# A change to a kernel

A Trainium2 kernel in raw Bass. Each change is traced through the code before it is run; then its result is given, and at the end why.

## The inputs

From the reference program:

~~~python
D_MODEL = 1024
BATCH = 1
SEQ = 512
DEPTH = 2
HEAD_DIM = 64
ATTN_HQ = 8
ATTN_HKV = 2
ATTN_GROUP = ATTN_HQ // ATTN_HKV
WINDOW = 128
ATTN_BLOCK = 128
ROT_DIM = HEAD_DIM // 4
ROPE_THETA = 500000.0
DN_H = 4
DN_DK = 64
DN_DV = 64
DN_CONV = 4
DN_CHUNK = 64
CV_GROUPS = 4
CV_C = CV_GROUPS * HEAD_DIM
CV_K = 31
ATTN_QW = ATTN_HQ * HEAD_DIM
ATTN_KVW = ATTN_HKV * HEAD_DIM
DN_KW = DN_H * DN_DK
DN_VW = DN_H * DN_DV
D_MIX = ATTN_QW + DN_VW + CV_C
IN_SIZES = (ATTN_QW, ATTN_KVW, ATTN_KVW, DN_KW, DN_KW, DN_VW, DN_H, DN_H, DN_VW, 2 * CV_C)
N_IN = ATTN_QW + 2 * ATTN_KVW + 2 * DN_KW + 2 * DN_VW + 2 * DN_H + 2 * CV_C
D_FF = 2816
N_EXPERTS = 8
TOP_K = 2
D_FF_EXPERT = 1024
N_DENSE = (DEPTH + 1) // 2
N_MOE = DEPTH // 2
EPS = 1e-6
kernel_name = 'hymba_style_swa_deltanet_conformer_moe_adaln'
~~~

The reference program's inputs, by name, type and shape:

~~~text
x: float32 [1, 512, 1024]
c: float32 [1, 1024]
positions: int32 [1, 512]
ada_w: float32 [2, 2, 1024, 3072]
ada_b: float32 [2, 2, 3072]
norm_mix_g: float32 [2, 1024]
norm_ffn_g: float32 [2, 1024]
w_in: float32 [2, 1024, 2312]
attn_sinks: float32 [2, 8]
dn_conv_w: float32 [2, 4, 768]
dn_a_log: float32 [2, 4]
dn_dt_bias: float32 [2, 4]
dn_norm_g: float32 [2, 64]
cv_dw_w: float32 [2, 31, 256]
cv_dw_b: float32 [2, 256]
cv_ln_g: float32 [2, 256]
cv_ln_b: float32 [2, 256]
w_out: float32 [2, 1024, 1024]
ffn_w_gate: float32 [1, 1024, 2816]
ffn_w_up: float32 [1, 1024, 2816]
ffn_w_down: float32 [1, 2816, 1024]
router_w: float32 [1, 1024, 8]
router_b: float32 [1, 8]
moe_w_gate: float32 [1, 8, 1024, 1024]
moe_w_up: float32 [1, 8, 1024, 1024]
moe_w_down: float32 [1, 8, 1024, 1024]
final_norm_g: float32 [1024]
~~~

## The kernel

This version passes the check below. Parts that the changes do not touch are left out, as marked.

~~~python
import numpy as np
import concourse.bass as bass
from concourse import mybir
from contextlib import ExitStack
F32 = mybir.dt.float32
F32R = mybir.dt.float32r
I32 = mybir.dt.int32
ALU = mybir.AluOpType
ACT = mybir.ActivationFunctionType
AX = mybir.AxisListType
P = 128
D = 1024
S = 512
DC = D // P
DEPTH = 2
# ... lines 16 to 21 left out
CV_K = 31
D_FF = 2816
FC = D_FF // P
NE = 8
FE = 1024 // P
N_IN_TILES = 18
# ... lines 28 to 49 left out
T_IN = [0, 70 + 16]
T_OUT = [18, 70 + 16 + 18]
# ... lines 52 to 55 left out
NT = 24
NUN = NT // 2
RING = 12
PAIRS = NB * NT // 2
UNITS = [("g", 0, 0), ("g", 0, 4), ("u", 0, 0), ("u", 0, 4), ("g", 1, 0), ("g", 1, 4), ("u", 1, 0), ("u", 1, 4),
         ("d", 0, 0), ("d", 1, 0), ("d", 0, 4), ("d", 1, 4)]
KD = FC // 2
U_IN = [1, 1 + 9 + 4 + 22 + 4]
U_OUT = [1 + 9, U_IN[1] + 9]
# ... lines 65 to 68 left out
G_IN, G_GATE, G_FFN, G_END = 8, 12, 20, 48
ORDER = [DK, DK + 1, DQ, DQ + 1, DV, DV + 1, CB, CB + 1, CA, CA + 1, V0, K0, Q0, Q0 + 1, Q0 + 2, Q0 + 3, DZ, DZ + 1]
I_CB, I_CA, I_V, I_K, I_Q, I_DZ = 6, 8, 10, 11, 12, 16
# ... lines 72 to 146 left out
def trunk(nc, xT, consts, params, pos, ada, w8, w11, wm, outT):
    ctx = ExitStack()
    with ctx:
        def sb(name, shape, dt=F32, stack=ctx):
            return stack.enter_context(nc.sbuf_tensor(name, [P] + shape, dt))
        sems = {}
        def sem(name):
            if name not in sems:
                sems[name] = ctx.enter_context(nc.semaphore(name))
            return sems[name]
# ... lines 157 to 160 left out
            hhi = sb("hhi", [DC, S], F32R, stack=room)
# ... lines 162 to 164 left out
        hlo = sb("hlo", [DC, S], F32R)
        mod = sb("mod", [96])
# ... lines 167 to 170 left out
        rstd = sb("rstd", [S])
        cact = sb("cact", [DC])
        with ExitStack() as room:
            raw = sb("raw", [2, KD * P], stack=room)
            whi = sb("whi", [2, KD * P], F32R, stack=room)
            wlo = sb("wlo", [2, KD * P], F32R, stack=room)
            scr = sb("scr", [26 * 1024], stack=room)
# ... lines 178 to 230 left out
        adac = scr[:, 17 * 1024:18 * 1024].rearrange("p (j n) -> p j n", j=4)
        def adar(g):
            at = (5, 7, 9, 11, 19, 21, 23, 5)[g] if g < G_IN else 13 + 2 * (g % 2)
            return scr[:, at * 1024:(at + 2) * 1024]
        def ada_ring(g):
            return (0, 1, 2, 3, 6, 7, 8, 0)[g] if g < G_IN else g % 2
        def ada_landed(engine, g):
            if g < G_IN:
                engine.wait_ge(sem(f"landed{ada_ring(g)}"), 32 if g == 7 else 16)
            else:
                engine.wait_ge(sem(f"landed{ada_ring(g)}"), 16 * (2 - g % 2 + (g - G_IN) // 2) + 16)
# ... lines 242 to 245 left out
        ps = ctx.enter_context(nc.psum_tensor("ps", [P, 8, 512], F32))
        def C(name, rows=P):
            lo, hi = C_COLS[name]
            return cst[0:rows, lo:hi]
        def PR(name, n=0, w=1, rows=P):
            lo, _ = P_COLS[name]
            return par[0:rows, lo + n:lo + n + w]
# ... lines 253 to 264 left out
        def side(ap, n):
            return ap[:, n * S:(n + 1) * S]
# ... lines 267 to 271 left out
        ST = unit(11)[:, 0:7 * 128].rearrange("p (n a j) -> p n a j", n=7, a=2)
        EX = [side(unit(3 + a // 2), a % 2).rearrange("p (c k) -> p c k", c=2) for a in range(4)]
        PT = [side(unit(9 + a // 2), a % 2).rearrange("p (c k q) -> p c k q", c=2, k=2) for a in range(4)]
        OSQ, ORMS, YD = unit(5), unit(6), unit(12)
# ... lines 276 to 279 left out
        UT, CY, ZT = unit(22), unit(23), unit(24)
# ... lines 281 to 292 left out
        def tile_of(kind):
            if kind < K0:
                return QT[kind]
            return {K0: KT, V0: VT, CB: side(CY, 0), CB + 1: side(CY, 1), DZ: side(ZT, 0), DZ + 1: side(ZT, 1)}[kind]
        def conv_in(i):
            return VV[:, i - 4, :] if i >= 4 else QK[:, i // 2, i % 2, :]
        def by_pe(g):
# ... lines 300 to 306 stand in the diff
            def load_ada(g):
                if g == G_IN:
                    sp.wait_ge(sem("sincos"), 2)
                if g == 7:
                    sp.wait_ge(sem("ada_used"), 1)
                elif g >= G_IN + 2:
                    sp.wait_ge(sem("ada_acc"), summed(g - 2))
                sp.dma_start(adar(g), ada[g, :, :]).then_inc(sem(f"landed{ada_ring(g)}"), 16)
            def load_ada_half(g, half):
                if g == G_FFN:
                    sp.wait_ge(sem("ylo_ready"), 6)
                elif half == 0:
                    sp.wait_ge(sem("ada_hstep"), 7 * (g - 1 - G_FFN) + 4)
                else:
                    sp.wait_ge(sem("ada_acc"), summed(g - 1))
                sp.dma_start(adah[:, half, :], ada[g, :, half * 1024:half * 1024 + 1024])\
                    .then_inc(sem(f"landed{4 + half}"), 16)
            def load_tile(g):
                if g >= 2:
                    sp.wait_ge(sem("lo_ready"), g - 1)
                wide = T_DN0 <= g < T_DN0 + 16
                at = g if g < T_DN0 else g - 16
                for first in (T_IN[0], T_IN[1] - 16):
                    if first <= at < first + N_IN_TILES:
                        at = first + ORDER[at - first]
# ... lines 332 to 382 left out
            sp.wait_ge(sem("ylo_ready"), 6 * DEPTH)
# ... lines 384 to 456 left out
        def _(pe):
# ... lines 458 to 466 left out
                    ins.then_inc(sem("ada_used"), 1)
                    return
                pe.wait_ge(sem("ada_acc"), summed(g))
# ... lines 470 to 472 left out
                ins.then_inc(sem("ada_used"), 1)
            def square_sum(s, k):
                pe.wait_ge(sem("sq_ready"), 8 * s + k + 1)
                ins = pe.matmul(ps[:, 2, :], C("ones"), squares_of(s)[:, k, :], start=(k == 0), stop=(k == DC - 1))
                if k == DC - 1:
                    ins.then_inc(sem("ssum_ready"), 1)
# ... lines 479 to 486 left out
                    pe.wait_ge(sem("lo_ready"), g + 1)
# ... lines 488 to 496 left out
                    ins.then_inc(sem("tile_done"), 1)
            def first_pair(g, h_done):
                pe.wait_ge(sem("lo_ready"), g + 2)
# ... lines 500 to 508 left out
                            ins.then_inc(sem("tile_done"), 1)
            def tile(g, slot, b, rhs_hi, rhs_lo, k0, kn, start, stop, chunk=None):
                part(g, slot, b, rhs_hi, rhs_lo, k0, range(kn), True, True, chunk, start, stop)
            for layer in range(DEPTH):
# ... lines 513 to 629 left out
                def absorb():
                    pe.wait_ge(sem("uw_ready"), v)
                    for hd, m, cp, u, cr, pr in units():
                        at = hd // 2 * 8 + 4 * cp + m
# ... lines 634 to 636 left out
                def scan_step(n):
# ... lines 638 to 642 left out
                        pe.wait_ge(sem("state_ready"), 7 * layer + n)
# ... lines 644 to 658 left out
                    pe.wait_ge(sem("state_ready"), 7 * v)
# ... lines 660 to 675 left out
                                pe.wait_ge(sem("o_chunks"), 8 * layer + 2 * m + hp)
# ... lines 677 to 682 left out
                            of_chunk(hp, 0, 2 * m + 1).then_inc(sem("o_chunks"), 1)
                def output_sums():
                    pe.wait_ge(sem("o_read"), v)
# ... lines 686 to 688 left out
                def rotate(c):
                    pe.wait_ge(sem("tile_copied"), 6 * layer + (2 if c == 4 else c + 3))
                    pe.wait_ge(sem("vtok_ready"), v)
                    if c != 4:
                        pe.wait_ge(sem("roped"), 5 * layer + c + 1)
                    pe.matmul(ps[:, 6, :], C("rot"), KT if c == 4 else QT[c], start=True, stop=True)\
                        .then_inc(sem("rot_done"), 1)
# ... lines 696 to 701 left out
                middle = {2: [lambda: norm_sum(0)], 3: [lambda: norm_sum(1)], 4: [lambda: norm_sum(2), keys_in_tokens],
                          5: [lambda: norm_sum(3)], 6: [columns, lambda: exponents(0)], 7: [lambda: query_scale(1)],
                          14: [solve], 15: [absorb]}
                after = {5: [combine_rows], 6: [lambda: query_scale(0), lambda: exponents(1)], 7: [gram],
                         8: [lambda: values_in_tokens(0)]}
                for lv in range(1, 6):
                    middle.setdefault(I_INV + lv - 1, []).append(lambda lv=lv: inverse_x(lv))
# ... lines 709 to 721 stand in the diff
                        pe.wait_ge(sem("bank_free1"), U_IN[layer])
                        first_pair(T_IN[layer], 16 * layer)
                        gates_of_tokens()
                    elif t == 1:
                        pass
                    elif t in middle:
                        part(*args, range(0, 4), True, False)
                        for piece in middle[t]:
                            piece()
                        part(*args, range(4, 8), False, True)
                    else:
# ... lines 733 to 746 stand in the diff
                    ins.then_inc(sem("scores_done"), 1)
                def probs_turned(i):
# ... lines 749 to 756 left out
                    ins.then_inc(sem("pt_done"), 1)
                def attend(i):
# ... lines 759 to 765 stand in the diff
                        for kb in range(first, 2):
                            ins = pe.matmul(ps[:, 4, at:at + 64], PT[i % 4][:, c, kb, :],
                                            VTOK[:, n - 1 + kb, 64 * a:64 * a + 64], start=(kb == first), stop=(kb == 1))
                    ins.then_inc(sem("pv_done"), 1)
                def out_turned(n):
                    pe.wait_ge(sem("on_ready"), 4 * layer + n + 1)
                    if n:
                        pe.wait_ge(sem("ylo_ready"), LO_OF[layer][n - 1])
                    else:
                        pe.wait_ge(sem("state_ready"), 7 * v)
                    for c in range(4):
                        ins = pe.transpose(ps[:, 5, c * P:(c + 1) * P], ON[:, c * P:(c + 1) * P], C("ident"))
                    ins.then_inc(sem("ot_done"), 1)
                def conv_sum(src, waited, done):
                    pe.wait_ge(sem(waited), v)
# ... lines 781 to 828 stand in the diff
                if layer == 1:
                    summed_squares(3)
                else:
                    square_sum(s, DC - 1)
                if layer == 0:
                    for j in range(2):
                        pe.wait_ge(sem(f"bank_free{j}"), U_GU0)
                    first_pair(T_GU0, 8)
                    for i in range(1, FC):
                        for j in range(2):
                            pe.wait_ge(sem(f"bank_free{j}"), U_GU0 + i)
# ... lines 840 to 842 left out
                    for n in range(DC):
                        pe.wait_ge(sem(f"bank_free{n % 2}"), U_DN0 + n // 2)
# ... lines 845 to 943 left out
                    def out_turned(c):
                        pe.wait_ge(sem("final_norm"), c + 1)
                        for k in range(DC):
                            ins = pe.transpose(ps[:, 2 * c + k // 4, (k % 4) * P:(k % 4) * P + P],
                                               yg[:, c, 1, k * P:(k + 1) * P], C("ident"))
                        ins.then_inc(sem("out_turned"), 1)
# ... lines 950 to 959 left out
        def _(act):
            count = {}
            def mark(ins, name, n=1):
                count[name] = count.get(name, 0) + n
                ins.then_inc(sem(name), 1)
                act.wait_ge(sem(name), count[name])
            def split(g):
                slot = g % 2
                width = KD * P if T_DN0 <= g < T_DN0 + 16 else DC * P
                act.wait_ge(sem(f"tile_in{slot}"), 16 * (g // 2) + 16)
                if g >= 2:
                    act.wait_ge(sem("tile_done"), g - 1)
                act.activation(whi[:, slot, 0:width], raw[:, slot, 0:width], ACT.Copy).then_inc(sem("hi_ready"), 1)
            def square(s, k):
                act.activation(squares_of(s)[:, k, :], x[:, k, :], ACT.Square).then_inc(sem("sq_ready"), 1)
# ... lines 975 to 988 left out
            def residual_done(first, n):
                act.wait_ge(sem(f"bank_free{n % 2}"), first + n // 2 + 1)
# ... lines 991 to 1005 left out
            def high(q):
# ... lines 1007 to 1013 left out
            for layer in range(DEPTH):
                v = layer + 1
                shifted(2 * layer)
                def free(t):
                    return sem(f"bank_free{t % 2}")
# ... lines 1019 to 1028 left out
                    act.activation(LN8, ps[0:8, 6, :], ACT.Ln, bias=C("eps", 8)).then_inc(sem("ln_ready"), 1)
# ... lines 1030 to 1039 left out
                def decays(kind, out):
                    act.wait_ge(sem("spread_done"), 2 * layer + kind + 1)
                    for u in range(NU):
                        ins = act.activation(cmp(out)[:, u, :], two(2 + 2 * kind)[:, u, :], ACT.Exp,
                                             bias=colb[:, u % 4, u // 4:u // 4 + 1])
# ... lines 1045 to 1048 left out
                def values_scaled(par):
                    act.wait_ge(sem("vtok_done"), 2 * layer + par + 1)
                    for u in range(8 * par, 8 * par + 8):
                        ins = act.activation(VBKBG[:, u, 0:64], ps[:, 6, u % 8 * 64:u % 8 * 64 + 64], ACT.Copy,
                                             scale=cole[:, u % 4, 2, u // 4:u // 4 + 1])
                    ins.then_inc(sem("vb_ready"), 1)
                def x_out(lv):
# ... lines 1056 to 1060 left out
                    act.activation(cmp(XX), two(2), ACT.Copy).then_inc(sem("xs_ready"), 1)
                def solved():
                    act.wait_ge(sem("uw_done"), v)
                    act.activation(UW, four_banks(), ACT.Copy).then_inc(sem("uw_ready"), 1)
                def values_by_token():
                    act.wait_ge(sem("vt_done"), v)
                    act.activation(VTOK, ps[:, 6, :].rearrange("p (n d) -> p n d", n=4), ACT.Copy)\
                        .then_inc(sem("vtok_ready"), 1)
                def absorbed():
# ... lines 1070 to 1081 stand in the diff
                        x_out(t - I_INV + 1)
                        if t == 9:
                            values_scaled(1)
# ... lines 1085 to 1108 left out
                        act.wait_ge(sem("tile_done"), T_IN[layer] + t + 1)
# ... lines 1110 to 1121 left out
                def exps(i):
                    p, at = i // 4 % 2, i // 2 % 2 * 4 + i % 2 * 2
                    lo = P if i < 4 else 0
                    act.wait_ge(sem("mx_ready"), STEPS * layer + i + 1)
                    for c in range(2):
                        ins = act.activation(EX[i % 4][:, c, lo:256], EX[i % 4][:, c, lo:256], ACT.Exp,
                                             bias=negm[p][:, at + c:at + c + 1], accum_out=rsum[p][:, at + c:at + c + 1])
# ... lines 1129 to 1131 left out
                def turned(i):
# ... lines 1133 to 1136 left out
                    act.activation(PT[i % 4][:, :, lo:2, :],
                                   ps[:, 2 + i % 2, :].rearrange("p (c k q) -> p c k q", c=2, k=2)[:, :, lo:2, :],
                                   ACT.Copy).then_inc(sem("pt_ready"), 1)
                def attended(n):
                    act.wait_ge(sem("ot_done"), 4 * layer + n + 1)
# ... lines 1142 to 1190 stand in the diff
                rms(s)
                if layer == 0:
                    act.wait_ge(sem("mod_ready"), 5)
# ... lines 1194 to 1197 left out
                if layer == 0:
                    for i in range(FC):
                        split(T_GU0 + 2 * i + 2)
                        act.wait_ge(sem("tile_done"), T_GU0 + 2 * i + 1)
                        act.wait_ge(sem("bank_free1"), U_GU0 + i)
                        act.activation(sg[:], ps[:, 0, :], ACT.Silu).then_inc(sem("bank_free0"), 1)
                        split(T_GU0 + 2 * i + 3)
                        act.wait_ge(sem("bank_free1"), U_GU0 + i + 1)
                        act.activation(ghi[:, i:i + 1, :], gt[:].unsqueeze(1), ACT.Copy).then_inc(sem("ghi_ready"), 1)
# ... lines 1207 to 1274 left out
                        act.wait_ge(sem("out_turned"), c + 1)
# ... lines 1276 to 1296 left out
        def _(dve):
            count = {}
            here = [0]
            def link(ins):
                here[0] += 1
                ins.then_inc(sem("dve_step"), 1)
                dve.wait_ge(sem("dve_step"), here[0])
            def mark(ins, name):
                count[name] = count.get(name, 0) + 1
                ins.then_inc(sem(name), 1)
                dve.wait_ge(sem(name), count[name])
            def tt(out, a, b, op=ALU.mult):
                return dve.tensor_tensor(out, a, b, op)
            def stt(out, a, s, b, op0=ALU.mult, op1=ALU.add):
                return dve.scalar_tensor_tensor(out=out, in0=a, scalar=s, in1=b, op0=op0, op1=op1)
            def split(g):
                slot = g % 2
                width = KD * P if T_DN0 <= g < T_DN0 + 16 else DC * P
                dve.wait_ge(sem("hi_ready"), g + 1)
                dve.tensor_tensor(wlo[:, slot, 0:width], raw[:, slot, 0:width], whi[:, slot, 0:width].bitcast(F32),
                                  ALU.subtract).then_inc(sem("lo_ready"), 1)
# ... lines 1318 to 1331 left out
            def modulation(lo, hi, s0=0, s1=0):
                mark(tt(mod[:, lo:hi], ps[:, 7, lo:hi], PR("adab", lo, hi - lo), ALU.add), "mod_ready")
                if s1 > s0:
                    mark(stt(sclg[:, s0:s1, :], mod[:].rearrange("p (s t k) -> p s t k", s=4, t=3)[:, s0:s1, 1, :], 1.0,
                             PR("ng", DC * s0, DC * (s1 - s0)).rearrange("p (s k) -> p s k", s=s1 - s0), ALU.add, ALU.mult),
                         "mod_ready")
            def square_added(s, k):
                dve.wait_ge(sem("sq_ready"), 8 * s + k + 1)
                if k > 1:
                    dve.wait_ge(sem("sq_added"), 6 * (s - 2) + k - 1)
                sq = squares_of(s)
                tt(sq[:, k, :], sq[:, k, :], sq[:, k - 1, :], ALU.add).then_inc(sem("sq_added"), 1)
            def ada_first(g, w):
                if g >= 4:
                    dve.wait_ge(sem("ada_used"), {4: 1, 6: 2, 7: 5}.get(g, G_IN))
                return dve.tensor_scalar(adac[:, g % 4, :], w, cact[:, 0:1], None, ALU.mult)
            def ada_groups(gs):
                for g in gs:
                    ada_landed(dve, g)
                for k in range(DC):
                    for g in gs:
                        j = g % 4
                        w = adar(g)[:, k * 256:(k + 1) * 256]
                        if k == 0:
                            ins = ada_first(g, w)
                        else:
# ... lines 1358 to 1363 stand in the diff
                for k in range(4 * half, 4 * half + 4):
                    w = adah[:, half, (k - 4 * half) * 256:(k - 4 * half) * 256 + 256]
                    if k == 0:
                        dve.wait_ge(sem("ada_used"), g - 1)
# ... lines 1368 to 1371 left out
                    ins.then_inc(sem("ada_acc") if k == DC - 1 else sem("ada_hstep"), 1)
# ... lines 1373 to 1383 left out
            dve.wait_ge(sem("ada_used"), G_IN)
# ... lines 1385 to 1393 left out
            for layer in range(DEPTH):
# ... lines 1395 to 1412 left out
                    dve.wait_ge(sem("tile_done"), T_IN[layer] + t + 1)
                    o, src = conv_in(t), ps[:, t % 2, :]
                    if t == 0 and layer == 0:
                        dve.wait_ge(sem("ada_used"), G_IN)
# ... lines 1417 to 1462 left out
                    dve.wait_ge(sem("tile_done"), T_IN[layer] + t + 1)
# ... lines 1464 to 1466 left out
                def roped(c):
                    q = KT if c == 4 else QT[c]
                    at = 5 * layer + (1 if c == 4 else c + 2)
                    dve.wait_ge(sem("rot_done"), at)
                    link(tt(ROTT, ps[:, 6, :], sinb[:]))
                    link(tt(q, q, cosb[:]))
                    mark(tt(q, q, ROTT, ALU.add), "roped")
# ... lines 1474 to 1477 left out
                def taps(m):
                    for _ in range(min(m, len(tap_list))):
# ... lines 1480 to 1484 left out
                        else:
                            dve.wait_ge(sem(f"tap{n}"), CV_K * layer + d)
                            ins = stt(o[:, d:], src[:, :S - d], w, o[:, d:])
                        ins.then_inc(sem(f"tap{n}"), 1)
                def state(n):
                    dve.wait_ge(sem("scan_done"), 7 * layer + n + 1)
                    new = ps[:, 5:8:2, 256 + n % 2 * 64:320 + n % 2 * 64]
                    if n == 0:
                        mark(dve.tensor_copy(ST[:, 0], new), "state_ready")
                    else:
                        for hp in range(2):
                            ins = stt(ST[:, n, hp, :], ST[:, n - 1, hp, :], egl[:, hp * 8 + n:hp * 8 + n + 1], new[:, hp, :])
                        mark(ins, "state_ready")
                def queries_less_absorbed():
                    dve.wait_ge(sem("wk_done"), v)
                    dve.wait_ge(sem("np_ready"), v)
                    for hp in range(2):
                        q = side(QG, hp).rearrange("p (m c j) -> p c m j", m=4, c=2)
# ... lines 1503 to 1509 stand in the diff
                    if t >= 13:
                        roped((4, 0, 1, 2, 3)[t - 13])
                    if t < 6:
                        short_conv(t)
                    if I_INV <= t < I_INV + 5:
# ... lines 1515 to 1522 stand in the diff
                        rows_end()
                    if t == 7:
# ... lines 1525 to 1534 left out
                    if layer == 0 and t in (6, 9):
                        ada_groups((G_IN + (2 if t == 6 else 3),))
                    if 10 <= t < 15:
                        taps((3, 3, 3, 4, 6)[t - 10])
                    if t == 15:
# ... lines 1540 to 1555 stand in the diff
                    ex = EX[i % 4][:, :, lo:256]
                    dve.wait_ge(sem("scores_done"), STEPS * layer + i + 1)
# ... lines 1558 to 1567 left out
                def normed(n):
# ... lines 1569 to 1579 left out
                def attended(n):
                    dve.wait_ge(sem("yhi_ready"), LO_OF[layer][n])
                    tt(hlo[:, 0:4, n * P:(n + 1) * P], ps[:, 5, :].rearrange("p (c q) -> p c q", c=4),
# ... lines 1583 to 1646 stand in the diff
                inverse(s)
                scaled(s)
# ... lines 1649 to 1651 left out
                if layer == 0:
                    dve.wait_ge(sem("xs_cleared"), 16 * NB)
                    for i in range(FC):
# ... lines 1655 to 1657 left out
                        dve.wait_ge(sem("tile_done"), T_GU0 + 2 * i + 2)
                        dve.wait_ge(sem("bank_free0"), U_GU0 + i + 1)
                        dve.wait_ge(sem("glo_ready"), i + 1)
                        tt(gt[:], ps[:, 1, :], sg[:]).then_inc(sem("bank_free1"), 1)
                        dve.wait_ge(sem("ghi_ready"), i + 1)
                        tt(glo[:, i, :], gt[:], ghi[:, i, :].bitcast(F32), ALU.subtract).then_inc(sem("glo_ready"), 1)
# ... lines 1664 to 1666 left out
                            dve.wait_ge(sem("ada_used"), G_FFN + FC)
# ... lines 1668 to 1675 left out
                    dve.wait_ge(sem("ada_used"), G_END)
                    modulation(2 * G_FFN + 8, 2 * G_END, 2, 4)
                else:
# ... lines 1679 to 1791 left out
                    def normed(c):
                        dve.wait_ge(sem("rms_ready"), 4 + c + 1)
                        dve.wait_ge(sem("htok_ready"), 8)
                        link(dve.reciprocal(rt[:, 88 + c:89 + c], rt[:, 84 + c:85 + c]))
                        stt(yg[:, c, 1, :], yg[:, c, 0, :], rt[:, 88 + c:89 + c], frow[:, 1, :], ALU.mult, ALU.mult)\
                            .then_inc(sem("final_norm"), 1)
# ... lines 1798 to 1805 left out
def _tiles(w):
    k, n = w.shape
    return w.reshape(k // P, P, n // P, P).transpose(2, 1, 0, 3).reshape(n // P, P, k)
def kernel(**inputs):
# ... lines 1810 to 1812 left out
    q_cols = np.concatenate([np.r_[c * 64:c * 64 + 64, (c + 4) * 64:(c + 4) * 64 + 64] for c in range(4)])
    db0 = 512 + 256 + 768
    in_cols = np.concatenate([q_cols, np.arange(512, db0), np.arange(db0 + 8, 2312)])
    out_rows = np.concatenate([q_cols, np.arange(512, 1024)])
# ... lines 1817 to 1823 stand in the diff
    tiles.append(np.zeros((2, P, D), np.float32))
    w8 = np.concatenate(tiles)
    which = {"g": a["moe_w_gate"][0], "u": a["moe_w_up"][0], "d": a["moe_w_down"][0]}
# ... lines 1827 to 1845 left out
    put("dng", np.tile(a["dn_norm_g"].T, (2, 1)))
# ... lines 1847 to 1863 left out
~~~

## The check

Each version is built for the chip and then run in the instruction-level simulator with its race detector on. The run must end, and the outputs must be finite and agree with the reference within bounds. A version can fail by a data race, a semaphore race, a deadlock, NaN or inf, wrong values, a read of memory that it has not written, or a refusal by the build. The simulator fills memory that was never written with NaN and refuses most reads of bytes that still belong to an earlier tile.

## Change 1, to the kernel above

~~~diff
--- before.py
+++ after.py
@@ -300,7 +300,10 @@
             return g in BY_PE
         def summed(g):
             return g + 1 - sum(p < g for p in BY_PE)
-        LO_OF = [[6 * layer + at for at in (1, 3, 5, 6)] for layer in range(DEPTH)]
+        LO_OF = [[6 * layer + at for at in (1, 2, 3, 4)] for layer in range(DEPTH)]
+        I_FILL = I_DZ
+        FILL_BANK = (4, 6)
+        OUT_BANK = (0, 1, 3, 4, 0, 1, 0, 1)
         block = ctx.enter_context(nc.Block())
         @block.sync
         def _(sp):
@@ -709,13 +712,9 @@
                     after.setdefault(I_INV + lv - 1, []).append(lambda lv=lv: inverse_y(lv))
                 middle[9].append(lambda: values_in_tokens(1))
                 middle[11].append(values_turned)
-                for c in range(5):
+                for c in range(4):
                     after.setdefault(12 + c, []).append(lambda c=c: rotate((4, 0, 1, 2, 3)[c]))
-                middle[16] = [lambda: scan_step(0)]
-                after[16].insert(0, lambda: scan_step(1))
-                middle[17] = [lambda: scan_step(2)]
-                after[17] = [lambda: scan_step(3)]
-                for t in range(N_IN_TILES):
+                for t in range(I_FILL):
                     pe.wait_ge(sem(f"bank_free{t % 2}"), U_IN[layer] + t // 2)
                     args = (T_IN[layer] + t, t % 2, t % 2, hhi, hlo, 0)
                     if t == 0:
@@ -733,14 +732,14 @@
                         part(*args, range(DC), True, True)
                     for piece in after.get(t, []):
                         piece()
-                pe.wait_ge(sem("roped"), 5 * v)
                 def scores(i):
                     n, r, b = i // 4, slice(64 * (i // 2 % 2), 64 * (i // 2 % 2) + 64), i % 2
                     lo = P if n == 0 else 0
                     if i >= 2:
                         pe.wait_ge(sem("mx_ready"), STEPS * layer + i - 1)
                     else:
-                        pe.wait_ge(sem(f"bank_free{b}"), U_IN[layer] + 9)
+                        pe.wait_ge(sem("roped"), 5 * layer + 3 + 2 * b)
+                        pe.wait_ge(sem(f"bank_free{b}"), U_IN[layer] + 8)
                     for c in range(2):
                         ins = pe.matmul(ps[:, b, c * 256 + lo:c * 256 + 256], QT[2 * b + c][r, n * P:(n + 1) * P],
                                         KT[r, (n - 1) * P + lo:(n + 1) * P], start=True, stop=True)
@@ -759,7 +758,9 @@
                     n, a, b = i // 4, i // 2 % 2, i % 2
                     first = 1 if n == 0 else 0
                     pe.wait_ge(sem("pt_ready"), STEPS * layer + i + 1)
-                    if i % 4 == 0 and n:
+                    if i == 0:
+                        pe.wait_ge(sem("bank_free0"), U_IN[layer] + 9)
+                    elif i % 4 == 0:
                         pe.wait_ge(sem("on_ready"), 4 * layer + n)
                     for c in range(2):
                         at = (2 * b + c) * P + a * 64
@@ -781,48 +782,85 @@
                     for n in range(2):
                         ins = pe.matmul(ps[:, 6, :], C("ones"), side(src, n), start=(n == 0), stop=(n == 1))
                     ins.then_inc(sem(done), 1)
+                def gate_tile(js):
+                    for j in js:
+                        t, k = I_FILL + j // DC, j % DC
+                        if k == 0:
+                            pe.wait_ge(sem("lo_ready"), T_IN[layer] + t + 1)
+                        w_hi = whi[:, t % 2, k * P:(k + 1) * P]
+                        w_lo = wlo[:, t % 2, k * P:(k + 1) * P]
+                        o = ps[:, FILL_BANK[j // DC], :]
+                        pe.matmul(o, w_hi, hhi[:, k, :], start=(k == 0), stop=False)
+                        pe.matmul(o, w_hi, hlo[:, k, :], start=False, stop=False)
+                        ins = pe.matmul(o, w_lo, hhi[:, k, :], start=False, stop=(k == DC - 1))
+                        if k == DC - 1:
+                            ins.then_inc(sem("tile_done"), 1)
+                scan_step(0)
+                gate_tile(range(0, 3))
+                rotate(3)
+                gate_tile(range(3, 5))
                 scores(0)
+                gate_tile(range(5, 6))
                 scores(1)
+                gate_tile(range(6, 8))
+                pieces = {0: (8, 10), 1: (10, 12), 2: (12, 13), 3: (13, 14), 4: (14, 15), 5: (15, 16)}
                 for i in range(STEPS):
                     if i + 2 < STEPS:
                         scores(i + 2)
                     probs_turned(i)
                     if i:
                         attend(i - 1)
-                    if i in (0, 2, 4):
-                        scan_step(4 + i // 2)
-                    if i == 1:
-                        conv_sum(CY, "taps_done", "cmean_done")
-                    if i == 3:
-                        conv_sum(UT, "csq_ready", "cvar_done")
-                    if i % 4 == 1 and i > 4:
-                        out_turned(i // 4 - 1)
-                    if i == 6:
-                        pe.wait_ge(sem("crms_ready"), v)
+                    if i < 6:
+                        scan_step(i + 1)
+                        gate_tile(range(*pieces[i]))
+                    if i == 7:
+                        pe.wait_ge(sem("bank_free1"), U_IN[layer] + 9)
                         outputs()
                     if i == 9:
                         output_sums()
+                    if i == 11:
+                        pe.wait_ge(sem("osq_ready"), 2 * v)
+                        conv_sum(CY, "taps_done", "csum_done")
+                    if i % 4 == 1 and i > 4:
+                        out_turned(i // 4 - 1)
                 attend(STEPS - 1)
+                conv_sum(UT, "csq_ready", "csum_done")
                 if layer == 0:
-                    pe.wait_ge(sem("crms_ready"), 1)
                     for g in range(G_IN, G_GATE):
                         ada_sum(g)
                 s = 2 * layer + 1
-                pe.wait_ge(sem("ylo_ready"), 6 * v - 1)
-                part(T_OUT[layer], 0, 0, hhi, hlo, 0, range(4, 8), True, False)
+                def out_half(w, n, high):
+                    if n % 2 == 0:
+                        pe.wait_ge(sem("lo_ready"), T_OUT[layer] + w + 1)
+                    for k in range(4):
+                        at = n % 2 * 4 * P + k * P
+                        w_hi, w_lo = whi[:, w % 2, at:at + P], wlo[:, w % 2, at:at + P]
+                        o, r = ps[:, OUT_BANK[n], :], (4 if high else 0) + k
+                        pe.matmul(o, w_hi, hhi[:, r, :], start=(not high and k == 0), stop=False)
+                        pe.matmul(o, w_hi, hlo[:, r, :], start=False, stop=False)
+                        ins = pe.matmul(o, w_lo, hhi[:, r, :], start=False, stop=(high and k == 3))
+                    if n % 2:
+                        ins.then_inc(sem("tile_done"), 1)
+                    elif high:
+                        ins.then_inc(sem("out_half"), 1)
                 out_turned(3)
-                part(T_OUT[layer] + 1, 1, 1, hhi, hlo, 0, range(4, 8), True, False)
+                pe.wait_ge(sem("ylo_ready"), 6 * v - 2)
+                for w in range(2):
+                    out_half(w, 2 * w, False)
+                    out_half(w, 2 * w + 1, False)
                 pe.wait_ge(sem("ylo_ready"), 6 * v)
-                for n in range(DC):
-                    if n < 2:
-                        part(T_OUT[layer] + n, n, n, hhi, hlo, 0, range(4), False, True)
+                squares_due = {3: (0,), 4: (1, 2), 5: (3, 4), 6: (5,), 7: (6,)}
+                for w in range(2, DC):
+                    if w < 4:
+                        out_half(w, 2 * w - 4, True)
+                        out_half(w, 2 * w - 3, True)
                     else:
-                        pe.wait_ge(sem(f"bank_free{n % 2}"), U_OUT[layer] + n // 2)
-                        tile(T_OUT[layer] + n, n % 2, n % 2, hhi, hlo, 0, DC, True, True)
-                    if n and layer == 0:
-                        square_sum(s, n - 1)
-                    if layer == 0 and n >= 2:
-                        ada_sum(G_GATE + n - 2)
+                        pe.wait_ge(sem(f"bank_free{w % 2}"), U_OUT[layer] + w // 2)
+                        tile(T_OUT[layer] + w, w % 2, w % 2, hhi, hlo, 0, DC, True, True)
+                    if layer == 0:
+                        for k in squares_due.get(w, ()):
+                            square_sum(s, k)
+                        ada_sum(G_GATE + w - 2)
                 if layer == 0:
                     ada_sum(G_FFN - 2)
                     ada_sum(G_FFN - 1)
@@ -1070,12 +1108,13 @@
                     act.wait_ge(sem("wk_done"), v)
                     act.activation(cmp(NP), four_banks()[:, :, 0:64], ACT.Copy, scale=-1.0).then_inc(sem("np_ready"), 1)
                 def copied(t):
-                    act.activation(tile_of(ORDER[t]), ps[:, t % 2, :], ACT.Silu if t >= I_DZ else ACT.Copy)\
+                    bank = t % 2 if t < I_FILL else FILL_BANK[t - I_FILL]
+                    act.activation(tile_of(ORDER[t]), ps[:, bank, :], ACT.Copy)\
                         .then_inc(free(t), 1)
                     if I_V <= t < I_DZ:
                         act.wait_ge(free(t), U_IN[layer] + t // 2 + 1)
                         act.sem_inc(sem("tile_copied"), 1)
-                for t in range(N_IN_TILES):
+                for t in range(I_FILL):
                     if I_INV <= t < I_INV + 5:
                         if t == 9:
                             values_scaled(0)
@@ -1142,49 +1181,59 @@
                     act.activation(hhi[:, 0:4, n * P:(n + 1) * P], ps[:, 5, :].rearrange("p (c q) -> p c q", c=4), ACT.Copy)\
                         .then_inc(sem("yhi_ready"), 1)
                 exps(0)
+                act.wait_ge(sem("tile_done"), T_IN[layer] + I_FILL + 1)
+                copied(I_FILL)
                 for i in range(STEPS):
                     if i + 1 < STEPS:
                         exps(i + 1)
                     turned(i)
-                    if i == 2:
-                        act.wait_ge(sem("cxc_ready"), v)
-                        act.activation(UT, CY, ACT.Square).then_inc(sem("csq_ready"), 1)
-                    if i == 4:
-                        act.wait_ge(sem("cvar_done"), v)
-                        mark(act.activation(rstd[:], ps[:, 6, :], ACT.Ln, scale=1.0 / 256, bias=C("eps")), "act_step")
-                        act.activation(rstd[:], rstd[:], ACT.Exp, scale=-0.5).then_inc(sem("crms_ready"), 1)
+                    if i == 3:
+                        split(T_OUT[layer])
+                    if i == 5:
+                        act.wait_ge(sem("tile_done"), T_IN[layer] + I_FILL + 2)
+                        copied(I_FILL + 1)
                     if i in (6, 10, 14):
                         attended(i // 4 - 1)
                     if i == 7:
-                        act.wait_ge(sem("cn_ready"), v)
-                        for n in range(2):
-                            ins = act.activation(side(CY, n), side(CY, n), ACT.Silu,
-                                                 scale=PR("lng", layer * 2 + n), bias=PR("lnb", layer * 2 + n))
-                        mark(ins, "act_step")
-                        act.activation(hhi[:, 6:8, :], CY.rearrange("p (a s) -> p a s", a=2), ACT.Copy)\
-                            .then_inc(sem("yhi_ready"), 1)
-                    if i == 8:
                         act.wait_ge(sem("o_chunks"), 8 * v)
                         act.activation(OSQ, ps[:, 6:8, :].rearrange("p b n -> p (b n)"), ACT.Square)\
                             .then_inc(sem("osq_ready"), 1)
+                    if i == 8:
+                        split(T_OUT[layer] + 1)
                     if i == 10:
                         act.wait_ge(sem("oss_done"), v)
-                        mark(act.activation(ORMS, ps[:, 6:8, :].rearrange("p b n -> p (b n)"), ACT.Ln, scale=1.0 / 64,
-                                            bias=C("eps")), "act_step")
-                        act.activation(ORMS, ORMS, ACT.Exp, scale=-0.5).then_inc(sem("orms_ready"), 1)
-                    if i == 12:
-                        act.wait_ge(sem("yd_ready"), v)
-                        act.activation(hhi[:, 4:6, :], YD.rearrange("p (a s) -> p a s", a=2), ACT.Copy)\
-                            .then_inc(sem("yhi_ready"), 1)
+                        act.activation(ORMS, ps[:, 6:8, :].rearrange("p b n -> p (b n)"), ACT.Copy)\
+                            .then_inc(sem("osq_ready"), 1)
+                    if i == 13:
+                        act.wait_ge(sem("cxc_ready"), v)
+                        act.activation(UT, CY, ACT.Square).then_inc(sem("csq_ready"), 1)
+                act.wait_ge(sem("osq_ready"), 2 * v)
+                mark(act.activation(ORMS, ORMS, ACT.Ln, scale=1.0 / 64, bias=C("eps")), "act_step")
+                act.wait_ge(sem("csum_done"), 2 * v)
+                mark(act.activation(rstd[:], ps[:, 6, :], ACT.Ln, scale=1.0 / 256, bias=C("eps")), "act_step")
                 attended(3)
+                act.activation(rstd[:], rstd[:], ACT.Exp, scale=-0.5).then_inc(sem("crms_ready"), 1)
+                act.activation(ORMS, ORMS, ACT.Exp, scale=-0.5).then_inc(sem("orms_ready"), 1)
+                for j in range(2):
+                    act.wait_ge(free(j), U_IN[layer] + 9)
+                act.activation(ZT, ZT, ACT.Silu).then_inc(sem("orms_ready"), 1)
+                act.wait_ge(sem("cn_ready"), v)
+                for n in range(2):
+                    ins = act.activation(side(CY, n), side(CY, n), ACT.Silu,
+                                         scale=PR("lng", layer * 2 + n), bias=PR("lnb", layer * 2 + n))
+                mark(ins, "act_step")
+                act.activation(hhi[:, 6:8, :], CY.rearrange("p (a s) -> p a s", a=2), ACT.Copy).then_inc(sem("yhi_ready"), 1)
+                act.wait_ge(sem("yd_ready"), v)
+                act.activation(hhi[:, 4:6, :], YD.rearrange("p (a s) -> p a s", a=2), ACT.Copy).then_inc(sem("yhi_ready"), 1)
                 if layer == 0:
                     gate_weights(1)
                 s = 2 * layer + 1
-                for n in range(DC):
-                    if n:
-                        residual_done(U_OUT[layer], n - 1)
-                        square(s, n - 1)
-                    split(T_OUT[layer] + n + 2)
+                squares_due = {3: (0, 1), 4: (2, 3), 5: (4,), 6: (5,), 7: (6,)}
+                for w in range(DC):
+                    for n in squares_due.get(w, ()):
+                        residual_done(U_OUT[layer], n)
+                        square(s, n)
+                    split(T_OUT[layer] + w + 2)
                 table_for_roots()
                 residual_done(U_OUT[layer], DC - 1)
                 square(s, DC - 1)
@@ -1358,6 +1407,17 @@
                             dve.wait_ge(sem("ada_step"), 7 * (summed(g) - 1) + k)
                             ins = stt(adac[:, j, :], w, cact[:, k:k + 1], adac[:, j, :])
                         ins.then_inc(sem("ada_acc") if k == DC - 1 else sem("ada_step"), 1)
+            def ada_part(g, k0, ks):
+                if k0 == 0:
+                    ada_landed(dve, g)
+                for k in range(k0, k0 + ks):
+                    w = adar(g)[:, k * 256:(k + 1) * 256]
+                    if k == 0:
+                        ins = ada_first(g, w)
+                    else:
+                        dve.wait_ge(sem("ada_step"), 7 * (summed(g) - 1) + k)
+                        ins = stt(adac[:, g % 4, :], w, cact[:, k:k + 1], adac[:, g % 4, :])
+                    ins.then_inc(sem("ada_acc") if k == DC - 1 else sem("ada_step"), 1)
             def ada_half(g, half):
                 n = g - G_FFN
                 dve.wait_ge(sem(f"landed{4 + half}"), 16 * n + 16)
@@ -1503,7 +1563,7 @@
                         ins = tt(q, q, ps[:, 2 + 2 * hp:4 + 2 * hp, :]
                                  .rearrange("p c (m j) -> p c m j", j=P)[:, :, :, 64:128], ALU.subtract)
                     ins.then_inc(sem("r_ready"), 1)
-                for t in range(N_IN_TILES):
+                for t in range(I_FILL):
                     if t == 7:
                         query_scaled(0)
                         query_scaled(1)
@@ -1515,8 +1575,7 @@
                         level(t - I_INV + 1)
                     if t == 6:
                         keys_scaled()
-                    if t < 16:
-                        split(T_IN[layer] + t + 2)
+                    split(T_IN[layer] + t + 2)
                     if t == 1:
                         rows_begin()
                     if t == 3:
@@ -1540,16 +1599,6 @@
                         taps(2)
                         queries_less_absorbed()
                         taps(3)
-                    if t == 16:
-                        state(0)
-                        taps(3)
-                        state(1)
-                        split(T_IN[layer] + 18)
-                    if t == 17:
-                        state(2)
-                        taps(3)
-                        split(T_IN[layer] + 19)
-                        state(3)
                 def maxima(i):
                     n, p, b, at = i // 4, i // 4 % 2, i % 2, i // 2 % 2 * 4 + i % 2 * 2
                     lo = P if n == 0 else 0
@@ -1583,64 +1632,80 @@
                        hhi[:, 0:4, n * P:(n + 1) * P].bitcast(F32), ALU.subtract).then_inc(sem("ylo_ready"), 1)
                 cy = CY.rearrange("p (a s) -> p a s", a=2)
                 link(dve.tensor_scalar(nsink, PR("sink", layer * 8, 8), -1.0, None, ALU.mult))
+                roped(2)
+                state(0)
+                roped(3)
                 for i in range(STEPS):
                     maxima(i)
-                    if i < 2:
-                        taps(6 if i == 0 else 2 * CV_K)
-                    if i == 1:
+                    if 2 <= i < 8:
+                        state(i - 1)
+                    if i in (6, 10, 14):
+                        normed(i // 4 - 1)
+                    if i in (8, 12):
+                        attended(i // 4 - 2)
+                    if i < 6:
+                        taps(2)
+                    if i == 6:
+                        taps(2 * CV_K)
                         for n in range(2):
                             dve.wait_ge(sem(f"tap{n}"), CV_K * v)
                         dve.sem_inc(sem("taps_done"), 1)
-                    if i in (2, 4, 6):
-                        state(3 + i // 2)
-                    if i == 3:
-                        dve.wait_ge(sem("cmean_done"), v)
+                    if i == 7:
+                        split(T_OUT[layer])
+                    if i == 8:
+                        dve.wait_ge(sem("o_chunks"), 8 * v)
+                        dve.wait_ge(sem("osq_ready"), 2 * layer + 1)
+                        mark(dve.tensor_scalar(YD, ps[:, 6:8, :].rearrange("p b n -> p (b n)"), PR("dng", layer), None, ALU.mult),
+                             "o_read")
+                    if i == 9:
+                        split(T_OUT[layer] + 1)
+                    if i == 12:
+                        dve.wait_ge(sem("csum_done"), 2 * layer + 1)
                         mark(stt(cy, ps[:, 6:7, :].broadcast_to([P, 2, S]), -1.0 / 256, cy), "cxc_ready")
-                    if i in (6, 10, 14):
-                        normed(i // 4 - 1)
-                    if i == 7:
-                        dve.wait_ge(sem("crms_ready"), v)
-                        dve.wait_ge(sem("csq_ready"), v)
-                        tt(cy, cy, rstd[:].unsqueeze(1).broadcast_to([P, 2, S])).then_inc(sem("cn_ready"), 1)
-                    if i in (8, 12):
-                        attended(i // 4 - 2)
-                    if i == 9:
-                        dve.wait_ge(sem("yhi_ready"), 6 * layer + 2)
-                        tt(hlo[:, 6:8, :], cy, hhi[:, 6:8, :].bitcast(F32), ALU.subtract).then_inc(sem("ylo_ready"), 1)
-                        dve.wait_ge(sem("o_chunks"), 8 * v)
-                        for j in range(2):
-                            dve.wait_ge(sem(f"bank_free{j}"), U_IN[layer] + 9)
-                        dve.wait_ge(sem("osq_ready"), v)
-                        mark(stt(YD, ps[:, 6:8, :].rearrange("p b n -> p (b n)"), PR("dng", layer), ZT, ALU.mult, ALU.mult),
-                             "o_read")
-                    if i == 13:
-                        dve.wait_ge(sem("orms_ready"), v)
-                        tt(YD, YD, ORMS).then_inc(sem("yd_ready"), 1)
-                    if i == 15:
-                        dve.wait_ge(sem("yhi_ready"), 6 * layer + 4)
-                        tt(hlo[:, 4:6, :], YD.rearrange("p (a s) -> p a s", a=2), hhi[:, 4:6, :].bitcast(F32), ALU.subtract)\
-                            .then_inc(sem("ylo_ready"), 1)
+                    if layer == 0 and i in (11, 13, 14, 15):
+                        ada_part(G_GATE, (11, 13, 14, 15).index(i) * 2, 2)
                 attended(2)
                 normed(3)
                 attended(3)
+                dve.wait_ge(sem("crms_ready"), v)
+                dve.wait_ge(sem("csq_ready"), v)
+                tt(cy, cy, rstd[:].unsqueeze(1).broadcast_to([P, 2, S])).then_inc(sem("cn_ready"), 1)
+                dve.wait_ge(sem("orms_ready"), 2 * layer + 1)
+                link(tt(YD, YD, ORMS))
+                dve.wait_ge(sem("orms_ready"), 2 * v)
+                tt(YD, YD, ZT).then_inc(sem("yd_ready"), 1)
+                dve.wait_ge(sem("yhi_ready"), 6 * layer + 5)
+                tt(hlo[:, 6:8, :], cy, hhi[:, 6:8, :].bitcast(F32), ALU.subtract).then_inc(sem("ylo_ready"), 1)
+                dve.wait_ge(sem("yhi_ready"), 6 * layer + 6)
+                tt(hlo[:, 4:6, :], YD.rearrange("p (a s) -> p a s", a=2), hhi[:, 4:6, :].bitcast(F32), ALU.subtract)\
+                    .then_inc(sem("ylo_ready"), 1)
                 if layer == 0:
                     gate_weights(1)
-                def residual(n, j, done, gate, uses):
-                    dve.wait_ge(sem("tile_done"), done)
+                def residual(n, j, done, gate, uses, bank=None):
+                    bank = j if bank is None else bank
+                    if done:
+                        dve.wait_ge(sem("tile_done"), done)
                     dve.wait_ge(sem(f"bank_free{j}"), uses)
-                    stt(x[:, bass.ds(n, 1), :], ps[:, j:j + 1, :], mod[:, bass.ds(n + gate, 1)], x[:, bass.ds(n, 1), :])\
+                    stt(x[:, bass.ds(n, 1), :], ps[:, bank:bank + 1, :], mod[:, bass.ds(n + gate, 1)], x[:, bass.ds(n, 1), :])\
                         .then_inc(sem(f"bank_free{j}"), 1)
                 if layer == 0:
                     dve.wait_ge(sem("ada_used"), G_GATE)
                     modulation(2 * G_IN, 2 * G_GATE)
                 s = 2 * layer + 1
-                for n in range(DC):
-                    residual(n, n % 2, T_OUT[layer] + n + 1, layer * 48 + 16, U_OUT[layer] + n // 2)
-                    split(T_OUT[layer] + n + 2)
-                    if layer == 0:
-                        ada_groups((G_GATE + n,))
-                    elif 1 <= n < DC - 1:
-                        square_added(3, n)
+                chunks_due = {2: (0, 1), 3: (2, 3), 4: (4,), 5: (5,), 6: (6,), 7: (7,)}
+                added_due = {4: (1,), 5: (2, 3), 6: (4, 5), 7: (6,)}
+                for w in range(DC):
+                    for n in chunks_due.get(w, ()):
+                        done = {0: 0, 1: 3, 2: 0, 3: 4}.get(n, n + 1)
+                        if not done:
+                            dve.wait_ge(sem("out_half"), 2 * layer + n // 2 + 1)
+                        residual(n, n % 2, done and T_OUT[layer] + done, layer * 48 + 16, U_OUT[layer] + n // 2, OUT_BANK[n])
+                    split(T_OUT[layer] + w + 2)
+                    if layer == 0 and w:
+                        ada_groups((G_GATE + w,))
+                    if layer == 1:
+                        for k in added_due.get(w, ()):
+                            square_added(3, k)
                 if layer == 0:
                     dve.wait_ge(sem("ada_used"), G_FFN)
                     modulation(2 * G_GATE, 2 * G_FFN, 1, 2)
@@ -1817,7 +1882,9 @@
     tiles = []
     for layer in range(DEPTH):
         tiles.append(_tiles(a["w_in"][layer][:, in_cols]))
-        tiles.append(_tiles(a["w_out"][layer][out_rows]))
+        o = _tiles(a["w_out"][layer][out_rows])
+        halves = [np.concatenate([o[n][:, at:at + D // 2], o[n + 1][:, at:at + D // 2]], 1) for at in (0, D // 2) for n in (0, 2)]
+        tiles.append(np.concatenate([np.stack(halves), o[4:]]))
         if layer == 0:
             g, u = _tiles(a["ffn_w_gate"][0]), _tiles(a["ffn_w_up"][0])
             tiles.append(np.stack([g, u], 1).reshape(-1, P, D))
~~~

### Trace

1. The diff, in order.
 - Constants: `LO_OF` becomes 1,2,3,4. New `I_FILL`=16, `FILL_BANK`=(4,6), `OUT_BANK`=(0,1,3,4,0,1,0,1).
 - PE, input tiles: the loop stops at 16. Tiles 16 and 17 go to `gate_tile` in banks 4 and 6. `rotate(3)` and all scan steps move among the attention steps.
 - PE, scores and attend: new `roped` and `bank_free0` waits. Conv sums go to i==11 and after the loop, under `csum_done`.
 - PE, output: `out_half` with `out_half` and `tile_done`, in banks 0,1,3,4.
 - ACT: tiles 16 and 17 are copied without Silu. ORMS, rstd and ZT work moves to the end, on `osq_ready`, `orms_ready` and `crms_ready`.
 - DVE: new `ada_part`. The input loop stops at 16, and states, taps, norms and residuals move. `ada_part(G_GATE, ...)` runs at i = 11,13,14,15 in layer 0, touching `adac`, `adar(12)`, `ada_step` and `ada_acc`.
 - Host: the first four output tiles are repacked as halves.

2. Rotation. Does `rotate(3)` find its waits met? It waits `roped` >= 5*layer+4. DVE does keys, q0, q1 at t=13,14,15, then `roped(2)` makes four. `state(0)` sits between `roped(2)` and `roped(3)`, and PE issues `scan_step(0)` before `rotate(3)`, so neither blocks the other. `tile_copied` reaches 6*layer+6 from t=10..15. Scores(0) needs three (keys, q0, q1) and scores(1) needs all five: `5 * layer + 3 + 2 * b` gives 3 and 5.

3. Bank 6. Tile 17 starts at j=8, in step i=0. Its last prior reader is `ROTT` in `roped(3)`, and scores(1), earlier on PE, waited for `roped` = 5*layer+5. Closed. `outputs()` then waits `bank_free1` >= U_IN+9, which is ACT's copy of tile 17 at i==5. In `conv_sum(CY)`, PE waits `osq_ready` >= 2*v, which follows the copy of the sums to ORMS. `conv_sum(UT)` waits `csq_ready`, which follows `cxc_ready`, the DVE read of bank 6. Closed.

4. Bank 4. Tile 16 ends at j=7, before the loop. ACT copies it and increments `bank_free0` to U_IN+9, and attend(0) waits for that. Its first write follows `scan_step(0)`; the wait on `r_ready` that would cover DVE's read of banks 2 to 5 would be in left-out lines, so it is not judged.

5. Output tiles. Low halves use w=0,1 for n=0..3, high halves w=2,3. The host packs, for at=0, pairs (0,1) and (2,3), then at=512: four tiles, matching `2 * w` and `2 * w - 4`. `tile_done` rises once per w, on odd n. High n=0 and n=2 raise `out_half`, two per layer, matching `2 * layer + n // 2 + 1`. Residual 1 waits T_OUT+3, residual 3 waits T_OUT+4, then n+1. Tile w=4 waits `bank_free0` >= U_OUT+2, met by residuals 0 and 2. Bank 3 was last read by turned(15), which attend(15) waited on. Bank 4 was read by `normed(3)`, and `out_turned(3)` waits `on_ready` 4*layer+4. Closed.

6. `ylo_ready`. DVE increments four times in `attended`, then once for rows 6:8 and once for 4:6. ACT's `yhi_ready` goes 1..4, 5 (rows 6:8), 6 (rows 4:6). PE's low halves wait 6*v-2, and the rest wait 6*v. `out_turned(n)` waits for `LO_OF[n-1]` = n. Consistent.

7. `ada_part(G_GATE, ...)`: G_GATE is 12. At i=11 it runs k=0,1, at i=13 k=2,3, at i=14 k=4,5, at i=15 k=6,7. It writes `adac[:, g % 4, :]`, slot 0. The k==0 write goes through `ada_first`, whose wait is `{4: 1, 6: 2, 7: 5}.get(g, G_IN)`, so `ada_used` >= 8. Who used slot 0 before? Groups 4 and 8. Reaching 8 covers the sums of groups 0 to 7 only, and not the sum of group 8.

8. When does PE read group 8? The printed code has `for g in range(G_IN, G_GATE): ada_sum(g)` after `attend(STEPS - 1)` and `conv_sum(UT, ...)`. In the earlier code DVE first touched group 12 after `dve.wait_ge(sem("ada_used"), G_GATE)`, value 12, which protected the slot. The new calls precede that wait.

9. Might group 8 be one of `BY_PE` and bypass `adac`? The `BY_PE` list is left out. `adar(8)` is columns 13*1024 to 15*1024, and `adar(10)` is the same place. DVE consumes group 10 at t==6 through `ada_groups((G_IN + 2,))`, long before PE's `ada_sum(8)`. A PE sum straight from `adar(8)` would therefore not read group 8's weights, and the passing version would give wrong modulation. So group 8 is summed from `adac` slot 0, following `pe.wait_ge(sem("ada_acc"), summed(g))`. The suspicion stands.

10. Is there any order between the DVE writes and PE's read? PE reaches `ada_sum(8)` after `conv_sum(UT)`, which waits `csq_ready`. ACT increments that at its i==13 after `cxc_ready`, which DVE produces at i==12. So the i=11 writes always land before PE reads, and group 8's sum is already destroyed. For the last part, attend(15) waits `pt_ready`, that needs exps(15), and that needs only `maxima(15)`. The DVE `ada_part` for k=6,7 comes after `maxima(15)`, and nothing connects its writes to PE's read. `ada_acc` >= summed(8) was met long before. The read of slot 0 and the writes of k=6,7 are unordered: a data race on SBUF bytes.

11. Does the later ring reuse hold? Group 16 (slot 0) at w=4 follows residual 4, which waits T_OUT+5. PE ran `ada_sum(12)` at w=2, before that tile. Group 17 at w=5 follows `ada_sum(13)` at w=3. Those are ordered. Only group 12 lost its guard. Whether load 12 is issued by SP early enough depends on left-out lines.

12. Late ACT and DVE work. `orms_ready` rises twice per layer from one in-order engine, and DVE waits 2*layer+1 then 2*v. `mark` orders each Ln before its Exp. `YD` is written at i==8 after `osq_ready` 2*layer+1, so OSQ has been computed before `o_read` releases banks 6 and 7. The ZT Silu waits on both `bank_free` at U_IN+9. These close.

13. Weighing. Banks, tile counts and output halves hold where printed. The one fault is the reuse of `adac` slot 0 for group 12 before PE has summed group 8. It is present on every schedule: the early part overwrites the live sum, and the last part is unordered with PE's read. The values would also be wrong, but the race detector meets the unordered accesses during the run, before any comparison. The forecast is a data race.

Verdict before the run: it fails with a data race (chance of passing: 5 in 100).

### Result

The version failed with a data race.

~~~text
RaceCondition: Single-core race (core 0)
READ(scr) without proper synchronization with prior op WRITE(scr) which is DVE instruction #335, but this READ is only synchronized with DVE instructions through #333.
Prior Instruction I-13443 : DVE TensorScalarPtr wait:S[ada_step]>=70 out=[dt.float32@scr_set+17408:[[26624, 128], [1, 256]]] in=[dt.float32@scr_set+15104:[[26624, 128], [1, 256]], dt.float32@cact_set+7:[[8, 128], [1, 1]], dt.float32@scr_set+17408:[[26624, 128], [1, 256]]] op0=AluOpType.mult reverse0=False op1=AluOpType.add reverse1=False apply_transpose=False is_tensor_scalar_addr=False is_scalar_tensor_tensor=True is_tensor_tensor_scan=False negate_second_output=False  update:S[ada_acc]++1
Current Instruction I-3795 :  PE Matmult wait:S[ada_acc]>=6 out=[dt.float32@ps_set+3600:[[4096, 128], [1, 1]]] in=[dt.float32@cst_set+128:[[3374, 128], [1, 1]], dt.float32@scr_set+17408:[[26624, 128], [1, 128]]] start_tensor_calc=True stop_tensor_calc=True tile_size=(128, 128) tile_position=(0, 0) 
~~~

## Trying a fix

Steps 7 to 10 found it. PE reads group 8 (`ada_acc` >= 6) at column 17408, slot 0 of `adac`; DVE #335 (`ada_step` >= 70, group 12, k=7) writes it. The write must wait for group 8's sum, which moves inside the attention loop lest that wait deadlock.

~~~diff
--- before.py
+++ after.py
@@ -822,4 +822,6 @@
                         pe.wait_ge(sem("osq_ready"), 2 * v)
                         conv_sum(CY, "taps_done", "csum_done")
+                        if layer == 0:
+                            ada_sum(G_IN)
                     if i % 4 == 1 and i > 4:
                         out_turned(i // 4 - 1)
@@ -827,5 +829,5 @@
                 conv_sum(UT, "csq_ready", "csum_done")
                 if layer == 0:
-                    for g in range(G_IN, G_GATE):
+                    for g in range(G_IN + 1, G_GATE):
                         ada_sum(g)
                 s = 2 * layer + 1
@@ -1393,5 +1395,5 @@
             def ada_first(g, w):
                 if g >= 4:
-                    dve.wait_ge(sem("ada_used"), {4: 1, 6: 2, 7: 5}.get(g, G_IN))
+                    dve.wait_ge(sem("ada_used"), {4: 1, 6: 2, 7: 5, G_GATE: G_IN + 1}.get(g, G_IN))
                 return dve.tensor_scalar(adac[:, g % 4, :], w, cact[:, 0:1], None, ALU.mult)
             def ada_groups(gs):
~~~

Group 12's first write now waits `ada_used` >= 9, raised by group 8's sum at PE step 11. By then `osq_ready` >= 2 says that ACT has copied bank 7, where the sum likely lands. PE's printed waits up to there need DVE only through `maxima(11)`, so no cycle shows. The total of `ada_used` is unchanged, and groups 13 to 19 keep their guards. Left-out waits and later code that this race hid remain the risk. Chance of passing: 80 in 100.

The patched version passed the check.

The patched version passed, but was not run on a chip. The patch cures the fault: group 12's first write follows group 8's sum, and the early `ada_part` calls stay. It gives up the overlap of that first write with PE's steps before the sum. The race message settles where the sum lands, which the forecast only called likely: `ps_set+3600` is 7 * 512 + 16, so it is column 16 of bank 7. No hunk was tested alone.

## Why change 1 failed

A ring slot may be refilled only after its previous user has been read; `adac[:, g % 4, :]` makes group 8 the user before group 12. Before the change, `dve.wait_ge(sem("ada_used"), G_GATE)` preceded group 12.

A chip would be harmed: the code makes PE sum group 12's partial products as group 8's, and the Trainium skill's architecture page says engines synchronize only through semaphores.

The trace in hindsight. Steps 7, 8 and 10 decided it and hold.

Step 6 is false in one place: "`LO_OF[n-1]` = n" holds for layer 0 only; the value is 6*layer + n. Its conclusion still stands. Step 1 is loose where it puts `rotate(3)` and all scan steps among the attention steps: `scan_step(0)` and `rotate(3)` stand before `scores(0)`, as step 2 uses them, and only scan steps 1 to 6 are in the attention loop.

Step 9 argued around the left-out `BY_PE`; the message settles it, since PE's sum reads slot 0 of `adac`. Step 4 left the bank 4 guard before tile 16 open, and step 11 left load 12's timing open. Both rest on left-out lines; the patched version, which keeps both, passed. That the failing version's final values are wrong was not shown, since its run stopped at the race.

To carry over. When a producer's work for a ring slot is moved earlier, take the slot's previous user and check that a wait now in front of the first write, directly or through a chain of other waits, is met only after that user's last read; here an old wait further down had supplied the guard.
